# A change to a kernel

A Trainium2 kernel in raw Bass. Each change is traced through the code before it is run; then its result is given, and at the end why.

## The inputs

From the reference program:

~~~python
D_MODEL = 1024
BATCH = 1
SEQ = 256
DEPTH = 2
CHUNK = 64
D_FF = 4096
LN_EPS = 1e-5
NORM_EPS = 1e-6
H_A = 4
DK_A = 128
DV_A = 128
CONV_K = 4
A_QK = H_A * DK_A
A_V = H_A * DV_A
H_B = 4
D_B = 128
B_PREV = 8
REL_CLIP = 128
B_W = H_B * D_B
H_C = 8
HKV_C = 2
G_C = H_C // HKV_C
D_C = 64
WINDOW = 128
C_PREV = WINDOW // CHUNK
C_Q = H_C * D_C
C_KV = HKV_C * D_C
N_BRANCH = 3
IN_SPLITS = (A_QK, A_QK, A_V, H_A, H_A, A_V, B_W, B_W, B_W, C_Q, C_KV, C_KV)
D_IN = sum(IN_SPLITS)
N_EVEN = (DEPTH + 1) // 2
N_ODD = DEPTH // 2
EPS = 1e-6
ROPE_THETA = 10000.0
D_FF_2 = -(-(8 * D_MODEL) // (3 * 256)) * 256
CONV_WIDTH = D_MODEL // 2
POOL_WIDTH = D_MODEL - CONV_WIDTH
POOL_WINDOWS = (2, 4, 8, 16)
POOL_GROUP = POOL_WIDTH // len(POOL_WINDOWS)
SHORT_CONV_K = 3
EVEN_IN = 3 * CONV_WIDTH + POOL_WIDTH
HEAD_DIM = 64
NSA_WIDTH = D_MODEL // 2
NSA_HEADS = NSA_WIDTH // HEAD_DIM
NSA_KV_GROUPS = 2
GROUP_SIZE = NSA_HEADS // NSA_KV_GROUPS
KV_WIDTH = NSA_KV_GROUPS * HEAD_DIM
def setup_inputs(seed=0):
    out = dict(first_inputs(seed))
    for name, value in second_inputs(seed + 1).items():
        if name != "x":
            out[name + "_2"] = value
    return out
def setup_inputs(seed=0):
    import zlib
    import numpy as np
    out = dict(_drawn_inputs(seed))
    spreads = {}
    factors = {'b_in': 8.0,
     'a_log': 3.249,
     'gdn_norm_g': 8.0,
     'rel_bias': 8.0,
     'sinks': 8.0,
     'b_gate': 8.0,
     'q_norm_2': 8.0,
     'k_norm_2': 8.0,
     'cmp_pos_2': 6.027,
     'conf_dw_b_2': 7.311,
     'conf_ln_g_2': 4.925,
     'conf_ln_b_2': 8.0}
    for name, (base, spread) in spreads.items():
        noise = np.random.default_rng([zlib.crc32(name.encode()), seed]).standard_normal(out[name].shape)
        drawn = base * np.exp(spread * noise) if base else spread * noise
        out[name] = jnp.asarray(drawn.astype(out[name].dtype))
    for name, factor in factors.items():
        out[name] = (out[name] * factor).astype(out[name].dtype)
    return out
~~~

## The kernel

This version passes the check below. Parts that the changes do not touch are left out, as marked.

~~~python
# ... lines 1 to 4 stand in the diff
ALU = mybir.AluOpType
ACT = mybir.ActivationFunctionType
AX = mybir.AxisListType.X
F = mybir.dt.float32
R = mybir.dt.float32r
P = 128
T = 256
D = 1024
K = 1024
# ... lines 14 to 31 left out
C_CNT = C_SIN + 2 * 32
# ... lines 33 to 36 left out
def shape_constants():
    i = np.arange(P)[:, None]
    j = np.arange(P)[None, :]
    same = i // 64 == j // 64
# ... lines 41 to 57 left out
    before = np.where((i >= 64) & (j < 64), -NEG, abs(P + i - j))
# ... lines 59 to 66 left out
    seen = (n[None, :] < 15) & (n[None, :] * 16 + 31 <= pos[:, None])
    inv = 1.0 / (10000.0 ** (np.arange(0, 64, 2, dtype=np.float32) / np.float32(64)))
    ang = pos[:, None].astype(np.float32) * inv[None, :].astype(np.float32)
    for at, table in ((C_CM1, seen.astype(np.float32)), (C_CMB, np.where(seen, 0.0, NEG)),
                      (C_COS, np.cos(ang)), (C_SIN, np.sin(ang))):
        for t in range(2):
            out[:, at + 32 * t:at + 32 * t + 32] = table[t * P:(t + 1) * P]
    for g, w in enumerate((2, 4, 8, 16)):
        out[:, C_CNT + 16 * g:C_CNT + 16 * g + 16] = 1.0 / np.minimum(np.arange(16) + 1, w)
# ... lines 76 to 81 stand in the diff
    return slice(t * P, t * P + P)
def bcast(ap, *shape):
    return ap.to_broadcast(list(shape))
def over(ap, n):
    return ap.unsqueeze(2).to_broadcast([ap.shape[0], ap.shape[1], n])
def heads(ap, n):
    return ap.unsqueeze(1).to_broadcast([ap.shape[0], n, ap.shape[1]])
def flat(v):
    return v.rearrange("(r p) -> r p", p=P)
# ... lines 91 to 93 left out
    def up(self, *events, by=1):
        self.count += by
        for event in events:
            self.value[event] = self.count
        return self.handle, by
# ... lines 99 to 127 left out
        self.n, self.emptied, self.full = n, emptied, ("bank", use)
# ... lines 129 to 136 left out
        self.slots, self.after = [slot], after
        self.h, self.l = self.hi_out, self.lo_out = [self.part(v) for v in slot]
    def place_mixed(self, slot, after, mixed):
        self.slots, self.after, self.mixed = self.slots + [slot], self.after + after, mixed
# ... lines 141 to 144 left out
class Tiles:
    def __init__(self, nc, a, ctx):
# ... lines 147 to 160 left out
        self.PS = ctx.enter_context(nc.psum_tensor("PS", [P, 8, 512], F))
# ... lines 162 to 167 left out
        def at(kb, name, shape, dt=F):
# ... lines 169 to 183 left out
        self.more_slots = [tuple(at(72 + 8.125 * n + 4.0625 * m, f"W{'HL'[m]}{SPL + n}", [P, KU, UW], R) for m in range(2))
# ... lines 185 to 204 left out
    def mixer1_tiles(self, at):
# ... lines 206 to 226 left out
        self.W = {n: at(4 * i, f"g{n}", [P, 8, P]) for i, n in enumerate(("KBE", "VBT", "KDC", "UU"))}
        self.W["WT"] = at(16, "gWT", [P, 2, 8, 64])
        for i, some in enumerate((["DD", "MS0"], ["LL", "O0"], ["LT", "DS", "SSD"], ["QKD", "MS1", "O1"], ["AT"], ["BB"], ["BT"],
                                  ["PW", "BS"])):
            for n in some:
                self.W[n] = at(20 + 2 * i, f"g{n}", [P, 8, 64])
        self.WF = {n: self.W[n][:, :, :].rearrange("p h n -> p (h n)") for n in ("PW", "BB", "BT", "LT", "AT", "O0", "O1", "SSD")}
# ... lines 234 to 252 left out
    def odd_tiles(self, at):
# ... lines 254 to 282 left out
        self.MS = self.SX[:, 304:336]
    def vector_table(self):
        a = self.a
        groups = [[], [], []]
        for l in range(2):
            for key, c0, n in (("qb", 2056, 4), ("kb", 2568, 4), ("qc", 3592, 4), ("kc", 4104, 1),
                               ("qkv", 0, 12)):
                groups[0].append(((key, l), flat(a["b_in"][l, c0:c0 + n * P])))
# ... lines 291 to 338 left out
class Program:
# ... lines 340 to 342 left out
    def wait_ge(self, name, event):
        sig = self.s[name]
        value = sig.value[event] if self.counted else 0
        if self.passed.get(name, 0) < value:
            self.passed[name] = value
            self.e.wait_ge(sig.handle, value)
# ... lines 349 to 361 left out
    gd_flip = gd_flipped = gd_base = level_mask = level_first = level_mid = level_second = level_add = nothing
# ... lines 363 to 368 left out
class TensorProgram(Program):
    def emptied(self, b):
        self.wait_each(b.emptied)
# ... lines 372 to 393 left out
    def rows_part(self, u, k0, t, parts, x, first, last):
        k = self.k
        self.wait_ge("lo", u.n)
        for kk in range(u.nk):
            kt = k0 + kk
            self.wait_each(x.ready(kt, t))
            st, sp = first and kk == 0, last and kk == u.nk - 1
# ... lines 401 to 406 left out
        ended = ([u.used] if t == 1 else []) + ([bks[t].full for _, _, bks in parts] if last else [])
# ... lines 408 to 425 left out
    def seven_part(self, u, kt, hs, bks, qs, x, first, last):
# ... lines 427 to 437 left out
        if first:
            self.emptied(qs[0])
            self.emptied(qs[1])
        for b, c, (ah, al), (wh, wl), st, sp in ((qs[0], left, a11, b11, first, False), (bks[0], left, a12, b21, False, False),
                                                 (bks[0], right, s4, b22, False, False), (bks[1], left, a22, t4, False, False),
                                                 (qs[1], left, s1, t1, first, False), (qs[0], right, s2, t2, False, last),
                                                 (qs[1], right, s3, t3, False, last)):
# ... lines 445 to 448 left out
        ins.then_inc(*self.s["mm"].up(u.used, *([qs[0].full, qs[1].full] if last else [])))
# ... lines 450 to 544 left out
    def gd_rows(self, l, b):
# ... lines 546 to 548 left out
        for g in range(8):
            for r in HALVES:
                ins = self.e.matmul(k.PS[r, b.n, csl(g)], k.sc["GG"][r, g:g + 1].to_broadcast([64, 64]), k.cm["tri"][r, r],
# ... lines 552 to 560 left out
    def gd_products(self, l, j0, j1, b):
# ... lines 562 to 565 left out
        for g in range(8):
            for c, r in enumerate(HALVES):
                cols = slice(P * (g // 4) + 64 * c, P * (g // 4) + 64 * c + 64)
                ins = self.e.matmul(k.PS[r, b.n, csl(g)], k.QX[:, j0 + g % 4, cols], k.QX[:, j1 + g % 4, cols],
                                    start=True, stop=True)
        ins.then_inc(*self.s["mm"].up(b.full))
    def gd_flip(self, l, n, b):
        k = self.k
        self.wait_ge("gdn_v", (l, n))
        self.emptied(b)
        for g in range(8):
            for r in HALVES:
                ins = self.e.matmul(k.PS[r, b.n, csl(g)], k.W[n][r, g, :], k.ident[r, r], start=True, stop=True)
        ins.then_inc(*self.s["mm"].up(b.full))
    def level_first(self, l, n, b):
        k = self.k
# ... lines 582 to 606 stand in the diff
        self.wait_ge("gdn_v", (l, "vbt", 1))
        for t in range(2):
            self.emptied(ub[t])
            for h in range(4):
                for r in HALVES:
                    ins = self.e.matmul(k.PS[r, ub[t].n, tsl(h)], k.W["BT"][r, 4 * t + h, :], k.W["VBT"][r, 4 * t + h, :],
                                        start=True, stop=True)
            ins.then_inc(*self.s["mm"].up(ub[t].full))
        for b in wb:
            self.emptied(b)
        for g in range(8):
            for c, r in enumerate(HALVES):
                ins = self.e.matmul(k.PS[:, wb[c].n, csl(g)], k.W["KBE"][r, g, :], k.W["BT"][r, g, :], start=True, stop=True)
        ins.then_inc(*self.s["mm"].up(wb[0].full, wb[1].full))
    def gd_state(self, l, t, c, b, ba):
        k = self.k
        r = HALVES[c]
# ... lines 624 to 626 left out
        for h in range(4):
            ins = self.e.matmul(k.PS[r, b.n, tsl(h)], k.W["WT"][:, c, 4 * t + h, :], k.SS[:, tsl(h)], start=True, stop=True)
# ... lines 629 to 634 left out
    def gd_out(self, l, t, c, bb, b):
        k = self.k
        r = HALVES[c]
        first = t == 0 and c == 0
        if first:
# ... lines 640 to 642 left out
        def new(h):
            return k.W["UU"][r, h, :] if first else k.VN[r, tsl(h)]
        if b is not None:
            self.emptied(b)
            for h in range(4):
                ins = self.e.matmul(k.PS[:, b.n, tsl(h)], k.W["KDC"][r, 4 * t + h, :], new(h), start=True, stop=True)
            ins.then_inc(*self.s["mm"].up(b.full))
        self.wait_ge("gdn_a", (l, "AT"))
        if c == 0:
            self.emptied(bb)
        for h in range(4):
            ins = self.e.matmul(k.PS[r, bb.n, tsl(h)], k.W["AT"][r, 4 * t + h, :], new(h), start=True, stop=True)
        ins.then_inc(*self.s["mm"].up((l, "out", 2 * t + c), *([bb.full] if c == 1 else [])))
# ... lines 656 to 669 left out
    def conv_taps4(self, j, p, b):
# ... lines 671 to 675 left out
        for q in range(4):
            r = slice(32 * q, 32 * q + 32)
            c0 = j % 2 * T
            ins = self.e.matmul(k.PS[r, b.n, c0:c0 + T], k.DG[p // 4][:, p % 4, q, :], k.Z4[:, 4 * j + q, p:p + T],
# ... lines 680 to 690 left out
    def cmp_hidden(self, b):
# ... lines 692 to 696 left out
        for j in range(16):
            for n, r in enumerate(HALVES):
# ... lines 699 to 720 left out
    def cmp_out(self, b):
# ... lines 722 to 725 left out
        for n in range(2):
            for g in range(2):
                for m in range(2):
                    c0 = (2 * n + g) * 64
                    ins = self.e.matmul(k.PS[:, b.n, c0:c0 + 64], k.GH[:, m, 2 * n + g].rearrange("p c n -> p (c n)"),
# ... lines 731 to 760 left out
    def odd_scores(self, I, bb):
# ... lines 762 to 765 left out
        for b in bb:
            self.emptied(b)
        for some in ([[(0, 0), (0, 1)], [(1, 0), (1, 1)]] if t else [[(0, 0)], [(0, 1)], [(1, 0)], [(1, 1)]]):
            for x, n in some:
                h = I.hs[n]
                ins = self.e.matmul(I.score(bb, x, n), k.QTT[I.rows(h), h // 2, tsl(t)],
                                    k.KTT[I.rows(h), 2 * x + h // 4, 0:nk], start=True, stop=True, skip_group_check=True)
        ins.then_inc(*self.s["mm"].up(*[b.full for b in bb]))
# ... lines 774 to 780 left out
    def odd_out(self, I, b):
# ... lines 782 to 788 left out
        for part, n in ([(part, n) for part in parts for n in range(2)] if t else
                        [(part, n) for n in range(2) for part in parts]):
            h = I.hs[n]
            if part is None:
# ... lines 793 to 796 left out
            ins = self.e.matmul(I.out(b, n), v, p, start=part == (0, 0), stop=part is None, skip_group_check=True)
# ... lines 798 to 812 left out
class ScalarProgram(Program):
# ... lines 814 to 819 left out
    def cut(self, u):
# ... lines 821 to 824 left out
        if u.seven:
            self.wait_ge("mix", (u.n, "t4"))
            self.e.activation(u.hi_out, raw, ACT.Copy).then_inc(*self.s["hi"].up((u.n, "w")))
            self.e.activation(u.h2, u.mixed.rearrange("p k n -> p (k n)"), ACT.Copy).then_inc(*self.s["hi"].up(u.n))
            return
        self.e.activation(u.hi_out, raw, ACT.Copy).then_inc(*self.s["hi"].up(u.n))
    def turn_split(self, b, hi, lo, event):
        n = hi.shape[1]
        self.wait_ge("mm", b.full)
        self.e.activation(hi, self.k.PS[:, b.n, 0:n * P].rearrange("p (k n) -> p k n", k=n),
                          ACT.Copy).then_inc(*self.s["turn_hi"].up(event))
# ... lines 836 to 842 left out
    def rms_stats(self, seq, t, rg, x_half):
        k = self.k
        o = 40 + 2 * t
        first, second = k.ST[:, o:o + 1], k.ST[:, o + 1:o + 2]
        self.wait_each(x_half[0])
        self.e.activation(k.HN[:, t, 0:512], k.X[:, t, 0:512], ACT.Square,
                          accum_out=first).then_inc(*self.s["rms_a"].up((seq, t, "sq0")))
        self.wait_ge("const_v", "eps")
        self.wait_ge("rms_a", (seq, t, "sq0"))
        self.e.activation(first, first, ACT.Identity, bias=k.eps[1e-6],
# ... lines 853 to 858 left out
        self.e.activation(second, second, ACT.Sqrt, bias=first, scale=1.0 / D).then_inc(*self.s["rms_a"].up((seq, t, "root")))
    def half_sum(self, f, seq, sl, n, part, j, b, free):
        self.wait_each(free)
        self.wait_ge("mm", b.full)
        self.e.activation(f[2 + part][:, n, j * T:j * T + T], self.k.PS[:, b.n, 0:T],
                          ACT.Copy).then_inc(*self.s["ffn_a"].up((seq, sl, n, part, j)))
# ... lines 865 to 867 left out
    def hidden_split(self, f, seq, sl, n, event):
        kt = 4 * sl + 2 * n
        self.wait_ge("ffn_v", (seq, sl, n))
        self.e.activation(f[0][:, kt:kt + 2, :], f[3][:, n, :].rearrange("p (k n) -> p k n", k=2),
                          ACT.Copy).then_inc(*self.s["turn_hi"].up(event))
    def seven_split(self, f, hs, seq, sl, n, event):
        self.wait_ge("ffn_v", (seq, sl, n, "s4"))
        w = hs[0].shape[1]
        self.e.activation(hs[0], f[2][:, n, 0:w * P].rearrange("p (k n) -> p k n", k=w), ACT.Copy).then_inc(*self.s["turn_hi"].up(event))
    def seven_ends(self, seq, half, qs, q, scale, x_ready):
        self.wait_ge("mm", qs[0].full)
        self.e.activation(q, self.k.PS[:, qs[0].n, 0:256], ACT.Copy).then_inc(*self.s["ffn_a"].up((seq, "q1", half)))
# ... lines 880 to 883 left out
    def softmax_exp(self, A):
        k = self.k
        if A.sink is not None:
# ... lines 887 to 893 left out
    def att_turned(self, A, b):
        n = len(A.blocks) * P
        self.wait_ge("mm", b.full)
        self.e.activation(A.pt[:, 0:n], self.k.PS[:, b.n, 0:n], ACT.Copy).then_inc(*self.s["att_a"].up((A.id, "pt")))
    def out_hi(self, event, b, nt, t0, t, hi, lo, rows=slice(0, P)):
        src = self.k.PS[rows, b.n, 0:nt * P].rearrange("p (k n) -> p k n", k=nt)
        self.wait_ge("mm", b.full)
        self.e.activation(hi[rows, t0:t0 + nt, tsl(t)], src, ACT.Copy).then_inc(*self.s["turn_hi"].up(event))
# ... lines 902 to 921 left out
    def conv_first(self, l, j):
        k = self.k
        self.wait_ge("proj_a", (l, "q", j))
        self.e.activation(k.QX[:, j, :], k.QP[:, j, 3:259], ACT.Copy,
# ... lines 926 to 938 left out
        self.wait_ge("gdn_v", (l, "diag", 4))
        self.wait_ge("const_v", "eps")
        self.e.activation(k.NR, k.NR, ACT.Sqrt, bias=k.eps[1e-6]).then_inc(*self.s["gdn_a"].up((l, "rs")))
    def gd_decay(self, l, b):
        k = self.k
        self.wait_ge("gdn_v", (l, "dm"))
        self.e.activation(k.W["DD"], k.W["DD"], ACT.Exp).then_inc(*self.s["gdn_a"].up((l, "dd")))
    def gd_flipped(self, l, n, to, b):
        k = self.k
        self.wait_ge("mm", b.full)
        self.e.activation(k.WF[to], k.PS[:, b.n, :], ACT.Copy).then_inc(*self.s["gdn_a"].up((l, to)))
# ... lines 950 to 956 stand in the diff
            self.wait_ge("mm", ub[t].full)
            self.e.activation(k.W["UU"][:, 4 * t:4 * t + 4, :], k.PS[:, ub[t].n, :].rearrange("p (h n) -> p h n", h=4),
                              ACT.Copy).then_inc(*self.s["gdn_a"].up((l, "uu", t)))
        for c in range(2):
            self.wait_ge("mm", wb[c].full)
            self.e.activation(k.W["WT"][:, c], k.PS[:, wb[c].n, :].rearrange("p (g n) -> p g n", g=8),
                              ACT.Copy).then_inc(*self.s["gdn_a"].up((l, "wt", c)))
    def gd_sum(self, l, t, ba, bb):
        k = self.k
        self.wait_ge("gdn_v", (l, "o", t))
        for h in range(4):
            ins = self.e.activation(k.WF["PW"][:, tsl(h)], k.WF[f"O{t}"][:, tsl(h)], ACT.Square,
# ... lines 969 to 985 left out
    def mixed(self, g, b):
        k = self.k
        self.wait_ge("mm", b.full)
        self.e.activation(k.YTH[:, 4 + g, :], k.PS[:, b.n, 0:T], ACT.Copy,
                          scale=k.vec["pool_scale"][:, g:g + 1]).then_inc(*self.s["even_a"].up(("yh", 4 + g)))
    def even_values(self, t, b):
        k = self.k
        self.wait_ge("mm", b.full)
        self.e.activation(k.RV[:, t, :], k.PS[:, b.n, :], ACT.Copy).then_inc(*self.s["even_a"].up(("rv", t)))
    def channels(self, t, b):
# ... lines 996 to 998 left out
        self.e.activation(k.VP[:, :, 16 + t * P:16 + t * P + P], k.PS[:, b.n, :].rearrange("p (k n) -> p k n", k=4),
                          ACT.Copy).then_inc(*self.s["even_a"].up(("vp", t)))
    def even_part(self, part, j, b):
        k = self.k
        if part == 1:
            self.wait_ge("mm", b.full)
            self.e.activation(k.CG[:, j, :], k.PS[:, b.n, 0:T], ACT.Copy).then_inc(*self.s["even_a"].up(("cg", j)))
        if part == 0:
            self.wait_ge("even_v", ("y", j))
            self.e.activation(k.YTH[:, j, :], k.YC[:, j, :], ACT.Copy).then_inc(*self.s["even_a"].up(("yh", j)))
    def odd_kv(self, t, b):
# ... lines 1010 to 1012 left out
        self.e.activation(k.RT[t][:, 12:14, :], pv[:, 0], ACT.Copy)
        self.e.activation(k.VV[:, 2, t, :], k.PS[:, b.n, 128:256], ACT.Copy)
        self.e.activation(k.RT[t][:, 8:10, :], pv[:, 2], ACT.Copy)
        self.e.activation(k.VV[:, 0, t, :], k.PS[:, b.n, 384:512], ACT.Copy).then_inc(*self.s["odd_a"].up(("kv", t)))
    def odd_win(self, t, b):
        k = self.k
        self.wait_ge("mm", b.full)
        self.e.activation(k.RT[t][:, 10:12, :], k.PS[:, b.n, 0:128].rearrange("p (g d) -> p g d", d=64), ACT.Copy)
        self.e.activation(k.VV[:, 1, t, :], k.PS[:, b.n, 128:256], ACT.Copy)
        self.e.activation(k.SX[:, 256 + 24 * t:280 + 24 * t], k.PS[:, b.n, 256:280],
                          ACT.Sigmoid).then_inc(*self.s["odd_a"].up(("win", t), ("vv", t)))
    def rotate_norms(self, kind, h0, h1):
        k = self.k
        ms = k.MS[:, 0:24].rearrange("p (t h) -> p t h", t=2)[:, :, h0:h1]
# ... lines 1027 to 1044 left out
    def odd_q(self, t, b):
        k = self.k
        self.wait_ge("mm", b.full)
        self.e.activation(k.RT[t][:, 0:8, :], k.PS[:, b.n, :].rearrange("p (h d) -> p h d", d=64),
                          ACT.Copy).then_inc(*self.s["odd_a"].up(("rq", t)))
# ... lines 1050 to 1053 left out
    def cmp_turn(self, b):
        k = self.k
        self.wait_ge("mm", b.full)
        for m in range(2):
            self.e.activation(k.GH[:, m], k.PS[:, b.n, tsl(m)].rearrange("p (g i) -> p g i", g=4)
                              .unsqueeze(2).to_broadcast([P, 4, 4, 32]), ACT.Copy).then_inc(*self.s["odd_a"].up(("gh", m)))
    def features(self, kind, t, b):
# ... lines 1061 to 1063 left out
        self.e.activation(dst[:, :, tsl(t)], k.PS[:, b.n, :].rearrange("p (k n) -> p k n", k=4),
                          ACT.Copy).then_inc(*self.s["odd_a"].up(("qkt", kind, t)))
    def cmp_out(self, b):
# ... lines 1067 to 1069 left out
        for i in range(4):
            r = slice(32 * i, 32 * i + 32)
            self.e.activation(k.VCB[r, i], k.PS[r, b.n, 128:256].rearrange("p (g d) -> p g d", g=2),
                              ACT.Copy).then_inc(*self.s["odd_a"].up(("vcb", i)))
        kr = k.PS[:, b.n, 0:128].rearrange("p (g d) -> p g d", g=2)
        ms = k.MS[:, 24:26]
# ... lines 1076 to 1079 left out
    def cmp_keys(self, b):
        k = self.k
        self.wait_ge("mm", b.full)
        self.e.activation(k.KCT, k.PS[:, b.n, 0:256].rearrange("p (g n) -> p g n", g=2)[:, :, 0:32],
                          ACT.Copy).then_inc(*self.s["odd_a"].up("kct"))
# ... lines 1085 to 1088 left out
    def cmp_probs_turn(self, b):
        k = self.k
        self.wait_ge("mm", b.full)
        self.e.activation(k.PTC, k.PS[:, b.n, :].rearrange("p (m n) -> p m n", m=4), ACT.Copy).then_inc(*self.s["odd_a"].up("ptc"))
    def odd_turn(self, I, i, blocks, b):
        k = self.k
        c0 = i * 512
        self.wait_ge("mm", b.full)
        self.e.activation(I.pt[:, c0:c0 + 512], k.PS[:, b.n, :], ACT.Copy).then_inc(*self.s["odd_a"].up((I.id, "pt", i)))
# ... lines 1098 to 1104 left out
    def conf_back(self, t, b):
# ... lines 1106 to 1112 left out
        self.e.activation(k.OTH[:, 4:8, tsl(t)], k.ZS[:, :, tsl(t)], ACT.Copy).then_inc(*self.s["turn_hi"].up(("conf", t)))
class VectorProgram(Program):
# ... lines 1115 to 1126 left out
        up = self.s["mix"].up
# ... lines 1128 to 1146 left out
    def vectors(self, g, b):
        k = self.k
        r, c0 = k.staged[g]
        self.wait_ge("mm", b.full)
        self.e.tensor_copy(k.VEC[:, c0:c0 + r], k.PS[:, b.n, 0:r]).then_inc(*self.s["vec"].up(g))
# ... lines 1152 to 1218 left out
        up = self.s["ffn_v"].up
# ... lines 1220 to 1233 left out
    def seven_ends(self, seq, half, qs, q, scale, x_ready):
        k = self.k
        up = self.s["ffn_v"].up
        c0 = 512 * half
        q5, q6, q7 = k.PS[:, qs[1].n, 0:256], k.PS[:, qs[0].n, 256:512], k.PS[:, qs[1].n, 256:512]
        x11, x12, x21, x22 = [k.X[:, t, c:c + 256] for t in range(2) for c in (c0, c0 + 256)]
# ... lines 1240 to 1296 left out
    def z_inputs(self, l, t, b0, b1):
        k = self.k
        self.wait_ge("mm", b1.full)
        self.wait_ge("d_bias0", (l, "za"))
        self.e.tensor_tensor(k.Z[:, t, 256:512], k.PS[:, b1.n, 0:256], k.GB[:, 0, 264:520], ALU.add)
# ... lines 1302 to 1318 left out
    def softmax_max(self, A):
        if A.sink is not None:
# ... lines 1321 to 1330 left out
    def softmax_end(self, A):
        self.wait_ge("att_a", (A.id, "exp"))
        if A.sink is not None:
# ... lines 1334 to 1346 left out
        up = self.s["gdn_v"].up
# ... lines 1348 to 1360 left out
        up = self.s["gdn_v"].up
# ... lines 1362 to 1373 left out
        up = self.s["gdn_v"].up
# ... lines 1375 to 1405 left out
    def gd_diag(self, l, j0, n, b):
        k = self.k
        self.wait_ge("mm", b.full)
        self.e.tensor_tensor(k.W[n], k.PS[:, b.n, :].rearrange("p (g n) -> p g n", g=8), heads(k.half["ident"], 8),
                             ALU.mult).then_inc(*self.s["gdn_v"].up((l, "square", j0)))
        self.wait_ge("gdn_v", (l, "square", j0))
        self.e.tensor_reduce(k.NR[:, 2 * j0:2 * j0 + 8], k.W[n], AX, ALU.add).then_inc(*self.s["gdn_v"].up((l, "diag", j0)))
    def gd_factors(self, l, free):
        k = self.k
        up = self.s["gdn_v"].up
# ... lines 1416 to 1420 left out
        self.e.tensor_tensor(tok["B1"], k.sc["BE"], kn, ALU.mult).then_inc(*up((l, "b1")))
        self.e.tensor_scalar(tok["RQ"], qn, 128.0 ** -0.5, None, ALU.mult).then_inc(*up((l, "rq")))
        self.wait_ge("gdn_v", (l, "b1"))
        self.e.tensor_tensor(tok["B2"], tok["B1"], kn, ALU.mult).then_inc(*up((l, "b2")))
        self.wait_ge("gdn_v", (l, "rq"))
        self.e.tensor_tensor(tok["RQ2"], tok["RQ"], tok["RQ"], ALU.mult).then_inc(*up((l, "rq2")))
        self.wait_ge("gdn_v", (l, "b2"))
        self.wait_ge("gdn_a", (l, "ex"))
        self.e.tensor_tensor(tok["B3"], tok["B2"], k.EX[:, 0:8], ALU.mult).then_inc(*up((l, "b3")))
    def gd_decay(self, l, b):
# ... lines 1431 to 1433 left out
        self.e.scalar_tensor_tensor(out=k.W["DD"], in0=k.PS[:, b.n, :].rearrange("p (g n) -> p g n", g=8), scalar=-1.0,
# ... lines 1435 to 1437 left out
        self.e.tensor_tensor(k.W["DD"], k.W["DD"], heads(k.half["decay"], 8),
                             ALU.add).then_inc(*self.s["gdn_v"].up((l, "dm")))
    def gd_keys(self, l, t, b):
# ... lines 1441 to 1445 left out
        self.e.tensor_tensor(k.W["KBE"][:, g4, :], kv, over(k.tok["B3"][:, g4], P), ALU.mult)
        self.e.tensor_tensor(k.W["KDC"][:, g4, :], kv, over(k.EX[:, 8 + 4 * t:12 + 4 * t], P),
                             ALU.mult).then_inc(*self.s["gdn_v"].up((l, "kdc", t)))
    def gd_values(self, l, t, b):
# ... lines 1450 to 1452 left out
        self.wait_ge("gdn_v", (l, "b1"))
        self.e.tensor_tensor(k.W["VBT"][:, g4, :], k.PS[:, b.n, :].rearrange("p (h n) -> p h n", h=4),
                             over(k.tok["B1"][:, g4], P), ALU.mult).then_inc(*self.s["gdn_v"].up((l, "vbt", t)))
    def gd_lower(self, l, b1):
        k = self.k
        kk = k.PS[:, b1.n, :].rearrange("p (g n) -> p g n", g=8)
        self.wait_ge("gdn_a", (l, "dd"))
        self.wait_ge("gdn_g", (l, "bs"))
        self.e.tensor_tensor(k.W["DS"], k.W["DD"], k.W["BS"], ALU.mult).then_inc(*self.s["gdn_v"].up((l, "ds")))
        self.wait_ge("gdn_v", (l, "ds"))
        self.wait_ge("mm", b1.full)
        self.e.tensor_tensor(k.W["LL"], kk, k.W["DS"], ALU.mult).then_inc(*self.s["gdn_v"].up((l, "LL")))
    def gd_attend(self, l, b):
# ... lines 1466 to 1468 left out
        self.e.tensor_tensor(k.W["QKD"], k.PS[:, b.n, :].rearrange("p (g n) -> p g n", g=8), k.W["DD"],
                             ALU.mult).then_inc(*self.s["gdn_v"].up((l, "QKD")))
    def gd_base(self, l, n, src):
        k = self.k
        to, mask = {"bb": ("BB", "m1"), "bt": ("BT", "t1")}[n]
        self.wait_ge("gdn_v", (l, "LL"))
        if n == "bt":
            self.wait_ge("gdn_a", (l, "LT"))
        self.e.scalar_tensor_tensor(out=k.W[to], in0=k.W[src], scalar=-1.0, in1=heads(k.half[mask], 8), op0=ALU.mult,
                                    op1=ALU.mult).then_inc(*self.s["gdn_v"].up((l, n, "masked")))
        self.wait_ge("gdn_v", (l, n, "masked"))
        self.e.tensor_tensor(k.W[to], k.W[to], heads(k.half["ident"], 8), ALU.add).then_inc(*self.s["gdn_v"].up((l, n, 0)))
    def level_add(self, l, n, b1, b2):
        k = self.k
        if b1 is not None:
            self.wait_ge("mm", b1.full)
# ... lines 1485 to 1492 stand in the diff
        self.wait_ge("mm", b.full)
        self.wait_ge("gdn_a", (l, "uu", t))
        self.e.scalar_tensor_tensor(out=k.VN[r, :].rearrange("p (h n) -> p h n", h=4),
                                    in0=k.PS[r, b.n, :].rearrange("p (h n) -> p h n", h=4), scalar=-1.0,
                                    in1=k.W["UU"][r, 4 * t:4 * t + 4, :], op0=ALU.mult,
                                    op1=ALU.add).then_inc(*self.s["gdn_v"].up((l, "vn", 2 * t + c)))
    def gd_update(self, l, t, c, b):
        k = self.k
# ... lines 1501 to 1503 left out
        else:
            self.wait_ge("mm", (l, "seen", 2 * t + c))
            self.wait_ge("gdn_g", (l, "ssd", 2 * t + c))
            ins = self.e.tensor_tensor(k.SS, k.PS[:, b.n, :], k.WF["SSD"], ALU.add)
        ins.then_inc(*self.s["gdn_v"].up((l, "state", 2 * t + c)))
    def gd_sum(self, l, t, ba, bb):
        k = self.k
        o = k.WF[f"O{t}"]
        self.wait_ge("mm", bb.full)
        r = slice(0, P) if t else HALVES[1]
        if t == 0:
            self.e.tensor_copy(o[0:64, :], k.PS[0:64, bb.n, :])
# ... lines 1516 to 1519 left out
        self.e.tensor_tensor(o[r, :], k.PS[r, bb.n, :], o[r, :], ALU.add).then_inc(*self.s["gdn_v"].up((l, "o", t)))
    def gd_norm(self, l, t):
        k = self.k
        up = self.s["gdn_v"].up
        g4 = slice(4 * t, 4 * t + 4)
        v, o = k.tok["RT"][:, g4], k.WF[f"O{t}"]
# ... lines 1526 to 1568 left out
    def pooled(self, g):
# ... lines 1570 to 1582 left out
        c0 = C_CNT + 16 * g
# ... lines 1584 to 1587 left out
        self.e.tensor_tensor(k.PL[:, g, 0:16], cur[:, 16:32], k.CO[:, c0:c0 + 16],
# ... lines 1589 to 1625 left out
    def rotate_norms(self, kind, h0, h1):
        k = self.k
        up = self.s["odd_v"].up
        ms = k.MS[:, 0:24].rearrange("p (t h) -> p t h", t=2)[:, :, h0:h1]
# ... lines 1630 to 1645 left out
        up = self.s["odd_v"].up
# ... lines 1647 to 1680 left out
    def cmp_norm(self, b):
        k = self.k
        up = self.s["odd_v"].up
        kr = k.PS[:, b.n, 0:128].rearrange("p (g d) -> p g d", g=2)
        ms, kn = k.MS[:, 24:26], k.KCN[:, :, 0, :]
# ... lines 1686 to 1698 left out
        up = self.s["odd_v"].up
# ... lines 1700 to 1713 left out
        up = self.s["odd_v"].up
# ... lines 1715 to 1735 left out
    def odd_max(self, I, bb):
        k = self.k
        self.wait_ge("d_const", "landed")
        for i, (A, b) in enumerate(zip(I.views, bb)):
# ... lines 1740 to 1770 left out
        up = self.s["odd_v"].up
# ... lines 1772 to 1785 left out
class GpsimdProgram(Program):
# ... lines 1787 to 1840 left out
    def gd_factors(self, l, free):
        k = self.k
        self.wait_ge("gdn_v", (l, "b2"))
        self.wait_each(free)
        self.e.tensor_tensor(k.W["BS"], over(k.tok["B2"], 64), heads(k.half["strict"], 8),
                             ALU.mult).then_inc(*self.s["gdn_g"].up((l, "bs")))
    def level_mask(self, l, n, sz):
# ... lines 1848 to 1850 left out
        if n:
            self.wait_ge("mm", (l, "first", n - 1))
        self.e.tensor_tensor(k.W[f"MS{n % 2}"], k.W["LT"], heads(k.half[f"t{sz}"], 8),
                             ALU.mult).then_inc(*self.s["gdn_g"].up((l, "ms", n)))
    def gd_state(self, l, t, c, b, ba):
# ... lines 1856 to 1859 left out
        self.e.tensor_tensor(k.WF["SSD"].rearrange("p (h n) -> p h n", h=4), k.SS.rearrange("p (h n) -> p h n", h=4),
# ... lines 1861 to 1959 left out
class SyncProgram(Program):
# ... lines 1961 to 1965 left out
    def load(self, u, before):
        if before is not None:
# ... lines 1968 to 1981 left out
class Item:
# ... lines 1983 to 1988 left out
        self.at = [k.SX[:, o + 2 * i:o + 2 * i + 20] for i in range(2)]
# ... lines 1990 to 1992 left out
    def score(self, bb, x, n):
        c0 = x * self.nk if self.t else (2 * x + n) * P
        return self.k.PS[:, bb[n if self.t else 0].n, c0:c0 + self.nk]
# ... lines 1996 to 1999 left out
def wsrc(w, k0, nk, c0, nc_):
    return w[k0 * P:(k0 + nk) * P, c0:c0 + nc_].rearrange("(k p) n -> p k n", p=P)
# ... lines 2002 to 2004 left out
class Walk:
# ... lines 2006 to 2011 left out
        self.more = False
# ... lines 2013 to 2018 left out
    def load(self, n):
        if self.units is None or n >= len(self.units) or n in self.loaded:
# ... lines 2021 to 2023 left out
    def cut(self, n):
        if self.units is None or n >= len(self.units) or n in self.cuts:
# ... lines 2026 to 2028 left out
        if len(some) < (2 if u.seven else 1) or u.seven and self.mix_free is None:
# ... lines 2030 to 2038 left out
        if n + 1 < len(self.units) and self.units[n + 1].seven and n + 1 in self.loaded and self.mix_free is not None:
# ... lines 2040 to 2048 left out
    def take(self, src, seven=0):
        n = self.taken
        self.taken += 1
        if self.units is None:
# ... lines 2053 to 2061 left out
    def ahead(self, count, n=None):
        n = self.taken if n is None else n
# ... lines 2064 to 2067 left out
    def free(self, u):
        if self.units is not None:
# ... lines 2070 to 2075 left out
        self.more = False
        self.slots = [s for s in self.slots if s[0] not in self.k.more_slots]
    def bank(self):
        n, emptied = self.banks.pop(0)
        self.uses += 1
        return Bank(n, self.uses, emptied)
    def drop(self, b, *events):
        self.banks.append((b.n, list(events)))
# ... lines 2084 to 2118 left out
    def rows(self, w, nk, c0, parts, x, order=None, first_n=2, last_n=2):
# ... lines 2120 to 2127 left out
        for size in sizes:
            held = [(k0, self.take(wsrc(w, k0, min(KU, nk - k0), c0, wide))) for k0 in k0s[g:g + size]]
# ... lines 2130 to 2138 left out
    def cols(self, w, c0, nt, bks, x, steps=1):
        for k0 in range(0, 8, KU):
            u = self.take(wsrc(w, k0, KU, c0, nt * P))
# ... lines 2142 to 2146 left out
    def tiles(self, w, c0, bks, x):
        held = [(k0, self.take(wsrc(w, k0, 4, c0, 256))) for k0 in (0, 4)]
# ... lines 2149 to 2155 left out
    def down(self, w, nk, half, bks, qs, x, hs, last_n, ends):
# ... lines 2157 to 2167 left out
        first, done = True, 0
        for group in groups:
# ... lines 2170 to 2180 left out
            for t in range(2):
                for m, (k0, u) in enumerate(held):
                    if m == (len(held) - 1 if t == 0 else min(1, len(held) - 1)):
                        self.late()
                    self.e.rows_part(u, k0, t, [(0, 512, bks)], x, first and m == 0, group is late and m == len(held) - 1)
# ... lines 2186 to 2188 left out
            first = False
    def out_rows(self, w, nk, x, scale, ln, order=None, first_n=2, hs=None):
# ... lines 2191 to 2215 left out
        if hs:
            self.xt_until = self.taken + nk // KU * 2 - last_n
            qs = [self.bank(), self.bank()]
            yield from self.down(w, nk, 0, bks, qs, x, hs, 2, ends(0, qs))
        else:
            yield from self.rows(w, nk, 0, [(0, 512, bks)], x, order, first_n=first_n)
# ... lines 2222 to 2259 left out
    def ffn(self, wg, wu, wd, cg, cu, nf, scale, ln):
# ... lines 2261 to 2288 left out
        def group(sl, n):
            for part, (wm, c0) in enumerate(((wg, cg), (wu, cu))):
                bks = [self.bank(), self.bank()]
                for m, _ in enumerate(self.tiles(wm, c0 + 512 * sl + 256 * n, bks, self.x)):
# ... lines 2293 to 2318 left out
        self.slots += [(slot, [("mm", self.last_tile)]) for slot in k.xt_slots]
# ... lines 2320 to 2341 left out
    def attend(self, gens, fill):
        live, n = [], 0
        while gens or live:
# ... lines 2345 to 2347 left out
            live = [g for g in live if next(g, self) is not self]
# ... lines 2349 to 2422 left out
    def mixer1(self, l):
# ... lines 2424 to 2432 left out
        for part, c0 in enumerate((2056, 2568)):
            bks = [self.bank() for _ in range(4)]
            run(self.cols(w_in, c0, 4, bks, self.x))
# ... lines 2436 to 2464 left out
        def ending(gen, last, act):
            for n, _ in enumerate(gen):
                if n == last:
                    act()
                yield
        def inputs_a():
            for part in (0, 1, None, 2):
                if part is None:
                    b0, b1 = [self.bank(), self.bank()], [self.bank(), self.bank()]
                    def inputs_z():
                        for t in range(2):
                            e.z_inputs(l, t, b0[t], b1[t])
                            self.drop(b1[t], ("proj_v", (l, "z", t)))
                            self.drop(b0[t], ("proj_v", (l, "ba", t)))
                    yield from ending(self.rows(w_in, 8, 1536, [(0, 264, b0), (264, 256, b1)], self.x), 7, inputs_z)
# ... lines 2480 to 2482 left out
                yield from self.cols(w_in, 512 * part, 4, bks, self.x, steps=2)
# ... lines 2484 to 2514 left out
        def branch(i, n, x):
            for half in range(2):
                g = [self.bank(), self.bank()]
                yield from self.rows(a["w_gate"][l], 8, n * D + half * 512, [(0, 512, g)], self.x)
# ... lines 2519 to 2522 left out
                yield from self.rows(a[f"w_br_{i}"][l], 4, half * 512, [(0, 512, y)], x)
# ... lines 2524 to 2530 left out
        def others():
            yield from branch("b", 1, Operand(*k.OH["b"], lambda kt, t: done["b"]))
# ... lines 2533 to 2536 left out
            for half in range(2):
                g = [self.bank(), self.bank()]
                yield from self.rows(a["w_gate"][l], 8, half * 512, [(0, 512, g)], self.x)
# ... lines 2540 to 2565 left out
    def delta(self, l, fill, ot, free):
# ... lines 2567 to 2575 left out
        b1, b = self.bank(), self.bank()
        e.gd_products(l, 4, 4, b1)
        e.gd_diag(l, 4, "DS", b1)
# ... lines 2579 to 2583 left out
        b2, bk = self.bank(), [self.bank(), self.bank()]
        e.gd_products(l, 0, 4, b2)
# ... lines 2586 to 2588 left out
        e.gd_lower(l, b1)
        self.drop(b1, ("gdn_v", (l, "LL")))
        e.gd_attend(l, b2)
        self.drop(b2, ("gdn_v", (l, "QKD")))
        e.gd_base(l, "bb", "LL")
        fill(3)
        b1, b2 = self.bank(), self.bank()
        e.gd_flip(l, "LL", b1)
        e.gd_flipped(l, "LL", "LT", b1)
        self.drop(b1, ("gdn_a", (l, "LT")))
        e.gd_flip(l, "QKD", b2)
        e.gd_flipped(l, "QKD", "AT", b2)
        self.drop(b2, ("gdn_a", (l, "AT")))
        e.gd_keys(l, 0, bk[0])
        self.drop(bk[0], ("gdn_v", (l, "kdc", 0)))
        e.gd_base(l, "bt", "LT")
        fill(2)
        e.gd_keys(l, 1, bk[1])
        self.drop(bk[1], ("gdn_v", (l, "kdc", 1)))
        for t in range(2):
            b = self.bank()
            e.gd_turn(l, 8, t, b)
            e.gd_values(l, t, b)
            self.drop(b, ("gdn_v", (l, "vbt", t)))
        fill(2)
        for n, sz in enumerate((2, 4, 8, 16, 32)):
            e.level_mask(l, n, sz)
            b = self.bank()
            e.level_first(l, n, b)
            fill(2)
            e.level_mid(l, n, b)
            self.drop(b, ("gdn_a", (l, "pw", n)))
            b1 = self.bank() if sz < 32 else None
            b2 = self.bank()
            e.level_second(l, n, b1, b2)
            e.level_add(l, n, b1, b2)
            if b1 is not None:
                self.drop(b1, ("gdn_v", (l, "bb", n + 1)))
            self.drop(b2, ("gdn_v", (l, "bt", n + 1)))
            fill(2)
        ub, wb = [self.bank(), self.bank()], [self.bank(), self.bank()]
        e.gd_apply(l, ub, wb)
        e.gd_applied(l, ub, wb)
        for n in range(2):
            self.drop(ub[n], ("gdn_a", (l, "uu", n)))
        for n in range(2):
            self.drop(wb[n], ("gdn_a", (l, "wt", n)))
        fill(4)
        for t in range(2):
            bb = self.bank()
            ba = None
            for c in range(2):
# ... lines 2641 to 2651 left out
                e.gd_out(l, t, c, bb, b)
# ... lines 2653 to 2656 left out
            e.gd_sum(l, t, ba, bb)
            self.drop(ba, ("gdn_v", (l, "of", t)))
            self.drop(bb, ("gdn_v", (l, "o", t)))
        e.gd_norm(l, 1)
        ot[0] = self.turn_hl(lambda i: k.WF["O0"][:, tsl(i)], 4, 0, *k.OH["a"], 0, [[("gdn_v", (l, "gated", 0))]])
        fill(4)
        ot[1] = self.turn_hl(lambda i: k.WF["O1"][:, tsl(i)], 4, 1, *k.OH["a"], 0, [[("gdn_v", (l, "gated", 1))]])
# ... lines 2664 to 2700 left out
    def mixer_odd(self):
# ... lines 2702 to 2712 left out
        def project(c0, wd, first_n=2):
            bks = [self.bank(), self.bank()]
            run(self.rows(w, 8, c0, [(0, wd, bks)], self.x, first_n=first_n))
# ... lines 2716 to 2802 left out
        def item(n, t, hs):
# ... lines 2804 to 2806 left out
            bb = [self.bank() for _ in range(t + 1)]
            e.odd_scores(I, bb)
            I.views = []
            for i, b in enumerate(bb):
# ... lines 2811 to 2816 left out
            e.odd_max(I, bb)
            yield
            for i, A in enumerate(I.views):
                e.softmax_exp(A)
                self.drop(bb[i], ("att_a", (A.id, "exp")))
# ... lines 2822 to 2886 left out
        up, conv, live, tick, ticks = upper(), convolve(), [], 0, 0
        outs = 0
        while gens or live or conv:
# ... lines 2890 to 2896 left out
            live = [g for g in live if next(g, self) is not self]
            if up:
                if next(up, self) is self:
                    up = None
            elif conv:
                for _ in range(2):
                    if conv and next(conv, self) is self:
# ... lines 2904 to 2910 left out
    def out_odd(self, x):
# ... lines 2912 to 2916 left out
        def part(half, t, u, k0, last):
            if (half, t) not in bks:
                bks[half, t] = self.bank()
            e.rows_part(u, k0, t, [(0, 512, {t: bks[half, t]})], x, k0 == 0, last)
# ... lines 2921 to 3023 left out
def kernel(**inputs):
    import numpy as _np
    import concourse.bacc as _bacc
    from concourse import mybir as _mybir
    from concourse.bass_utils import run_bass_kernel_spmd as _run
# ... lines 3029 to 3038 left out
~~~

## The check

Each version is built for the chip and then run in the instruction-level simulator with its race detector on. The run must end, and the outputs must be finite and agree with the reference within bounds. A version can fail by a data race, a semaphore race, a deadlock, NaN or inf, wrong values, a read of memory that it has not written, or a refusal by the build. The simulator fills memory that was never written with NaN and refuses most reads of bytes that still belong to an earlier tile.

## Change 1, to the kernel above

~~~diff
--- before.py
+++ after.py
@@ -1,4 +1,5 @@
 from contextlib import ExitStack
+from itertools import product
 import numpy as np
 import concourse.bass as bass
 from concourse import mybir
@@ -76,6 +77,8 @@
     out[:, C_QUAD:C_QUAD + 32] = i % 32 == np.arange(32)[None, :]
     return out
 HALVES = [slice(0, 64), slice(64, P)]
+CROSSED = [(HALVES[0], HALVES[1]), (HALVES[1], HALVES[0])]
+QUADRANTS = [(r, r) for r in HALVES] + CROSSED
 def csl(g):
     return slice(g * 64, g * 64 + 64)
 def tsl(t):
@@ -582,25 +585,28 @@
         self.wait_ge("gdn_g", (l, "ms", n))
         self.wait_ge("gdn_v", (l, "bb", n))
         self.emptied(b)
-        for g in range(8):
-            for r in HALVES:
-                ins = self.e.matmul(k.PS[r, b.n, csl(g)], k.W[f"MS{n % 2}"][r, g, :], k.W["BB"][r, g, :], start=True, stop=True)
+        for g, (r, to) in product(range(4), QUADRANTS):
+            g = g if r is to else g + 4
+            ins = self.e.matmul(k.PS[to, b.n, csl(g)], k.W[f"MS{n % 2}"][r, g, :], k.W["BB"][r, g, :], start=True, stop=True)
         ins.then_inc(*self.s["mm"].up(b.full, (l, "first", n)))
     def level_second(self, l, n, b1, b2):
         k = self.k
         self.wait_ge("gdn_a", (l, "pw", n))
         self.wait_ge("gdn_v", (l, "bt", n))
-        if b1 is not None:
-            self.emptied(b1)
-            for g in range(8):
-                for r in HALVES:
-                    ins = self.e.matmul(k.PS[r, b1.n, csl(g)], k.W["BT"][r, g, :], k.W["PW"][r, g, :], start=True, stop=True)
-            ins.then_inc(*self.s["mm"].up(b1.full))
         self.emptied(b2)
-        for g in range(8):
-            for r in HALVES:
-                ins = self.e.matmul(k.PS[r, b2.n, csl(g)], k.W["PW"][r, g, :], k.W["BT"][r, g, :], start=True, stop=True)
-        ins.then_inc(*self.s["mm"].up(b2.full))
+        if b1 is None:
+            for g, (r, to) in product(range(4), QUADRANTS):
+                g = g if r is to else g + 4
+                ins = self.e.matmul(k.PS[to, b2.n, csl(g)], k.W["PW"][r, g, :], k.W["BT"][r, g, :], start=True, stop=True)
+            ins.then_inc(*self.s["mm"].up(b2.full))
+            return
+        self.emptied(b1)
+        for g, (r, to) in product(range(8), QUADRANTS):
+            if r is to:
+                ins = self.e.matmul(k.PS[to, b1.n, csl(g)], k.W["BT"][r, g, :], k.W["PW"][r, g, :], start=True, stop=True)
+            else:
+                ins = self.e.matmul(k.PS[to, b2.n, csl(g)], k.W["PW"][r, g, :], k.W["BT"][r, g, :], start=True, stop=True)
+        ins.then_inc(*self.s["mm"].up(b1.full, b2.full))
     def gd_apply(self, l, ub, wb):
         k = self.k
         self.wait_ge("gdn_v", (l, "bt", 5))
@@ -950,7 +956,10 @@
     def level_mid(self, l, n, b):
         k = self.k
         self.wait_ge("mm", b.full)
-        self.e.activation(k.WF["PW"], k.PS[:, b.n, :], ACT.Copy).then_inc(*self.s["gdn_a"].up((l, "pw", n)))
+        self.e.activation(k.WF["PW"][:, 0:256], k.PS[:, b.n, 0:256], ACT.Copy)
+        for r, to in CROSSED:
+            ins = self.e.activation(k.WF["PW"][r, 256:512], k.PS[to, b.n, 256:512], ACT.Copy)
+        ins.then_inc(*self.s["gdn_a"].up((l, "pw", n)))
     def gd_applied(self, l, ub, wb):
         k = self.k
         for t in range(2):
@@ -1485,8 +1494,14 @@
             self.e.scalar_tensor_tensor(out=k.WF["BB"], in0=k.PS[:, b1.n, :], scalar=-1.0, in1=k.WF["BB"], op0=ALU.mult,
                                         op1=ALU.add).then_inc(*self.s["gdn_v"].up((l, "bb", n + 1)))
         self.wait_ge("mm", b2.full)
-        self.e.scalar_tensor_tensor(out=k.WF["BT"], in0=k.PS[:, b2.n, :], scalar=-1.0, in1=k.WF["BT"], op0=ALU.mult,
-                                    op1=ALU.add).then_inc(*self.s["gdn_v"].up((l, "bt", n + 1)))
+        c0 = 0 if b1 is not None else 256
+        if c0:
+            self.e.scalar_tensor_tensor(out=k.WF["BT"][:, 0:c0], in0=k.PS[:, b2.n, 0:c0], scalar=-1.0, in1=k.WF["BT"][:, 0:c0],
+                                        op0=ALU.mult, op1=ALU.add)
+        for r, to in CROSSED:
+            ins = self.e.scalar_tensor_tensor(out=k.WF["BT"][r, c0:512], in0=k.PS[to, b2.n, c0:512], scalar=-1.0,
+                                              in1=k.WF["BT"][r, c0:512], op0=ALU.mult, op1=ALU.add)
+        ins.then_inc(*self.s["gdn_v"].up((l, "bt", n + 1)))
     def gd_new(self, l, t, c, b):
         k = self.k
         r = HALVES[c]
~~~

### Trace

1. Hunks in order.
- Imports and constants: `product`; `CROSSED` = (0:64→64:128), (64:128→0:64); `QUADRANTS` = two straight pairs, then `CROSSED`.
- `level_first`: groups 0-3 go straight into bank `b`, groups 4-7 go to the opposite partition half. Signal `mm` unchanged.
- `level_second`: `emptied(b2)` moves first. With `b1 is None`, the layout of `level_first` goes into `b2`. Otherwise straight products go into `b1`, crossed products into `b2`, interleaved, with one increment for both `full` events.
- `level_mid`: one ScalarE copy becomes three, writing `PW`; `gdn_a` is incremented on the last.
- `level_add`: the `BT` update becomes two or three VectorE instructions; `gdn_v` is incremented on the last.

2. Does `r is to` hold where intended? `[(r, r) for r in HALVES]` pairs one object with itself, so it is true. `CROSSED` pairs two different slice objects, so it is false.

3. `level_first` by hand, written as read rows → PSUM partitions, columns.
- Trip 1: g=0, 0:64 → 0:64, columns 0:64.
- Trip 2: g=0, 64:128 → 64:128, columns 0:64.
- Trip 3: g becomes 4, 0:64 → 64:128, columns 256:320.
- Trip 4: `product` rebinds g=0, so g becomes 4 again, 64:128 → 0:64, columns 256:320.
- Trip 11: g=2+4=6, 0:64 → 64:128, columns 384:448.
- Trip 16: g=7, 64:128 → 0:64, columns 448:512.
Sixteen matmuls cover 128 partitions × 512 columns once each. Every one has `start=True, stop=True`, so cleared written-bits harm no partial sum.

4. Does `level_mid` undo the crossing? `PW[:, 0:256]` takes groups 0-3 straight. `PW[0:64, 256:512]` takes `PS[64:128, ...]`, which holds the products of rows 0:64 (trip 3). `PW[64:128, 256:512]` takes `PS[0:64, ...]`. All of `PW` is written, with the old contents. The three copies write disjoint regions, all behind `wait_ge("mm", b.full)`. ScalarE's queue is strict FIFO. Whether the last copy's completion implies that of the first two, the Trainium skill does not say; this stays a small open risk.

5. `level_second` for n=0..3: per g, (0:64→0:64, `b1`), (64:128→64:128, `b1`), (0:64→64:128, `b2`), (64:128→0:64, `b2`). Over g=0..7 both banks are filled. `level_add` has c0=0 and updates `BT[r, 0:512]` from `PS[to, b2.n, 0:512]`, which matches. For n=4, `b1` is None and c0=256: columns 0:256 straight, 256:512 crossed, the layout of step 3. Values agree in both branches.

6. Waits that moved. `emptied(b1)` and `emptied(b2)` both precede the first matmul. The old separate `b1.full` increment is gone; `up(b1.full, b2.full)` gives both events one count, and `wait_ge` reads `sig.value[event]`, so the numbers follow. Matmuls complete in program order, so the last one's increment covers all 32. Can the earlier `emptied(b2)` deadlock? `b2` carries events from a `drop` made earlier in the walk, and TensorE formerly waited for them with only the `b1` matmuls in between, on which no earlier event depends. No cycle arises.

7. Does the `BT` update overtake TensorE's reads of `BT`, or `PW` get rewritten early? `wait_ge("mm", b2.full)` follows every matmul that reads `BT`. The next `level_mid` waits for the next `b.full`, which TensorE raises after this `level_second`. Both are ordered. The split `BT` instructions touch disjoint regions, so no read-after-write lies between them.

8. Are the crossed operands legal? The matmul's row position comes from the start of `lhsT`/`rhs` (equal, both `r`), and the column position from the output start; all are 0 or 64. In `scalar_tensor_tensor`, `in0` is in PSUM and `in1` in SBUF, the scalar is an immediate, so only one SBUF input exists and neither the refusal nor the hang rule for two SBUF inputs applies. For the copies whose input starts at partition 64 and output at 0, over 64 partitions, the Trainium skill gives no explicit ruling; a refusal remains possible at low weight.

9. Do different row tiles now write one bank × quadrant with nothing between them? Before the change, rows 0:64 always wrote partitions 0:64 and rows 64:128 wrote 64:128, so each quadrant of a bank had a single row tile. In `level_first` now: trip 2 is row tile 64, column tile 64, writing quadrants 2-3 of bank `b`; trip 3 is row tile 0, column tile 64, writing quadrants 2-3 of the same bank. Trip 1 (row tile 0) and trip 4 (row tile 64) share quadrants 0-1, and so do trip 4 and trip 5 (g=1, row tile 0), back to back.

10. What orders them? Only queue order: the loop holds no wait, and the single `then_inc` sits on trip 16. The Trainium skill, "TensorE: Matmul & The Clock Gate", states that matmuls at different tile positions run concurrently, starting about 4 ns apart, even though they start and end in program order. Trips 1-4 occupy four distinct 64×64 array tiles, so they overlap. The Trainium skill, "PSUM — Partial Sum Buffer", states that different row tiles may not access one bank at once, that software must synchronise them, and that such writes of one tiling mode into one bank × quadrant raise the collision error from four fp32 columns upward. These matmuls write 64 columns each. Disjoint columns (0:64 against 256:320) do not help. This is a PSUM bank conflict.

11. Does the unchanged code show the constraint being kept? In `gd_apply`, `k.PS[:, wb[c].n, csl(g)]` spans all 128 partitions from row tile `HALVES[c]`, and each c has its own bank. That is the separation which `level_first` now lacks.

12. The same question for `level_second`. With `b1` present: in `b1`, quadrants 0-1 see only row tile 0 and quadrants 2-3 only row tile 64; in `b2`, quadrants 2-3 see only row tile 0 and quadrants 0-1 only row tile 64. Each bank × quadrant keeps one row tile, so this branch is clean. With `b1 is None` (n=4) all four pairs go into `b2`, and the conflict of step 9 recurs.

13. Weighing. Values, coverage, semaphore counts and bank releases hold. The conflict in `level_first` is structural: it stands in the instruction stream at n=0 of layer 0, between trips 2 and 3, on every schedule, and repeats at each level and in the last `level_second`. The completion question of step 4 comes later and is only possible; a build refusal of the cross-half copies would come earlier but has little support. The version should pass only if the detector treats queue order as sufficient between row tiles. The forecast is a data race in the form of a PSUM bank conflict.

Verdict before the run: it fails with a data race (chance of passing: 36 in 100).

### Result

The version failed with a data race.

~~~text
PsumBankConflict: PSUM bank conflict (core 0): PE WRITE(PS) and the earlier PE WRITE(PS) both use PSUM bank 1, partitions 64-95, and nothing orders them: the earlier instruction is PE instruction #2595 and engine PE is only synchronized with PE instructions through #2561. PSUM collision: two Tensor Engine matmuls from different row tiles (stationary operands at SBUF partitions 64 and 0, tiling mode 64x64) write the same PSUM bank quadrant (partitions 64-127 and 64-127) without ordering. The PE array runs different row tiles of one tiling mode concurrently; on trn2 this is NRT error 1004 (PSUM_COLLISION) at 4 or more fp32 columns per matmul and silently wrong sums at 1-2 columns.
Prior Instruction I-13531 :  PE Matmult out=[dt.float32@PS_set+262656:[[4096, 64], [1, 64]]] in=[dt.float32@gBB_132_set+32768:[[512, 64], [1, 64]], dt.float32@gMS0_122_set+32768:[[512, 64], [1, 64]]] start_tensor_calc=True stop_tensor_calc=True tile_size=(64, 64) tile_position=(64, 64) 
Current Instruction I-13532 :  PE Matmult out=[dt.float32@PS_set+262912:[[4096, 64], [1, 64]]] in=[dt.float32@gBB_132_set+256:[[512, 64], [1, 64]], dt.float32@gMS0_122_set+256:[[512, 64], [1, 64]]] start_tensor_calc=True stop_tensor_calc=True tile_size=(64, 64) tile_position=(0, 64) 
~~~

## Trying a fix

Steps 9, 10 and 12 found it: PE writes I-13531 and I-13532 are trips 2 and 3 of `level_first`, row tiles 64 and 0, both in bank 1, partitions 64-127. Crossed products need their own bank there and in the last `level_second`.

~~~diff
--- before.py
+++ after.py
@@ -581,13 +581,14 @@
                 ins = self.e.matmul(k.PS[r, b.n, csl(g)], k.W[n][r, g, :], k.ident[r, r], start=True, stop=True)
         ins.then_inc(*self.s["mm"].up(b.full))
-    def level_first(self, l, n, b):
+    def level_first(self, l, n, b, b2):
         k = self.k
         self.wait_ge("gdn_g", (l, "ms", n))
         self.wait_ge("gdn_v", (l, "bb", n))
         self.emptied(b)
+        self.emptied(b2)
         for g, (r, to) in product(range(4), QUADRANTS):
-            g = g if r is to else g + 4
-            ins = self.e.matmul(k.PS[to, b.n, csl(g)], k.W[f"MS{n % 2}"][r, g, :], k.W["BB"][r, g, :], start=True, stop=True)
-        ins.then_inc(*self.s["mm"].up(b.full, (l, "first", n)))
+            g, at = (g, b) if r is to else (g + 4, b2)
+            ins = self.e.matmul(k.PS[to, at.n, csl(g)], k.W[f"MS{n % 2}"][r, g, :], k.W["BB"][r, g, :], start=True, stop=True)
+        ins.then_inc(*self.s["mm"].up(b.full, b2.full, (l, "first", n)))
     def level_second(self, l, n, b1, b2):
         k = self.k
@@ -595,11 +596,11 @@
         self.wait_ge("gdn_v", (l, "bt", n))
         self.emptied(b2)
-        if b1 is None:
+        self.emptied(b1)
+        if n == 4:
             for g, (r, to) in product(range(4), QUADRANTS):
-                g = g if r is to else g + 4
-                ins = self.e.matmul(k.PS[to, b2.n, csl(g)], k.W["PW"][r, g, :], k.W["BT"][r, g, :], start=True, stop=True)
-            ins.then_inc(*self.s["mm"].up(b2.full))
+                g, at = (g, b1) if r is to else (g + 4, b2)
+                ins = self.e.matmul(k.PS[to, at.n, csl(g)], k.W["PW"][r, g, :], k.W["BT"][r, g, :], start=True, stop=True)
+            ins.then_inc(*self.s["mm"].up(b1.full, b2.full))
             return
-        self.emptied(b1)
         for g, (r, to) in product(range(8), QUADRANTS):
             if r is to:
@@ -954,10 +955,10 @@
         self.wait_ge("mm", b.full)
         self.e.activation(k.WF[to], k.PS[:, b.n, :], ACT.Copy).then_inc(*self.s["gdn_a"].up((l, to)))
-    def level_mid(self, l, n, b):
+    def level_mid(self, l, n, b, b2):
         k = self.k
         self.wait_ge("mm", b.full)
         self.e.activation(k.WF["PW"][:, 0:256], k.PS[:, b.n, 0:256], ACT.Copy)
         for r, to in CROSSED:
-            ins = self.e.activation(k.WF["PW"][r, 256:512], k.PS[to, b.n, 256:512], ACT.Copy)
+            ins = self.e.activation(k.WF["PW"][r, 256:512], k.PS[to, b2.n, 256:512], ACT.Copy)
         ins.then_inc(*self.s["gdn_a"].up((l, "pw", n)))
     def gd_applied(self, l, ub, wb):
@@ -1490,12 +1491,12 @@
     def level_add(self, l, n, b1, b2):
         k = self.k
-        if b1 is not None:
+        if n < 4:
             self.wait_ge("mm", b1.full)
             self.e.scalar_tensor_tensor(out=k.WF["BB"], in0=k.PS[:, b1.n, :], scalar=-1.0, in1=k.WF["BB"], op0=ALU.mult,
                                         op1=ALU.add).then_inc(*self.s["gdn_v"].up((l, "bb", n + 1)))
         self.wait_ge("mm", b2.full)
-        c0 = 0 if b1 is not None else 256
+        c0 = 0 if n < 4 else 256
         if c0:
-            self.e.scalar_tensor_tensor(out=k.WF["BT"][:, 0:c0], in0=k.PS[:, b2.n, 0:c0], scalar=-1.0, in1=k.WF["BT"][:, 0:c0],
+            self.e.scalar_tensor_tensor(out=k.WF["BT"][:, 0:c0], in0=k.PS[:, b1.n, 0:c0], scalar=-1.0, in1=k.WF["BT"][:, 0:c0],
                                         op0=ALU.mult, op1=ALU.add)
         for r, to in CROSSED:
@@ -2629,15 +2630,14 @@
         for n, sz in enumerate((2, 4, 8, 16, 32)):
             e.level_mask(l, n, sz)
-            b = self.bank()
-            e.level_first(l, n, b)
+            b, b2 = self.bank(), self.bank()
+            e.level_first(l, n, b, b2)
             fill(2)
-            e.level_mid(l, n, b)
+            e.level_mid(l, n, b, b2)
             self.drop(b, ("gdn_a", (l, "pw", n)))
-            b1 = self.bank() if sz < 32 else None
-            b2 = self.bank()
+            self.drop(b2, ("gdn_a", (l, "pw", n)))
+            b1, b2 = self.bank(), self.bank()
             e.level_second(l, n, b1, b2)
             e.level_add(l, n, b1, b2)
-            if b1 is not None:
-                self.drop(b1, ("gdn_v", (l, "bb", n + 1)))
+            self.drop(b1, ("gdn_v", (l, "bb" if sz < 32 else "bt", n + 1)))
             self.drop(b2, ("gdn_v", (l, "bt", n + 1)))
             fill(2)
~~~

Each bank and quadrant now sees one row tile; readers take the crossed half from `b2`, and both banks are released after their reads. The new risk is the bank count: two banks, not one, are held over `fill(2)`. `gd_apply` takes four just after such a fill, so the filler likely leaves room. A changed bank rotation could also show a left-out slip, which weighs less. Chance of passing: 77 in 100.

The patched version passed the check.

The run confirms that one row tile per bank and quadrant passes, and that a second bank can be held over `fill(2)`; that room had been guessed from the four banks that `gd_apply` takes, because the filler code is left out. The patch cures the fault and keeps the crossed products, though it was not run on a chip. It gives up one bank per level during that fill and one in the last `level_second`. No run tested the hunk for the last `level_second` alone.

## Why change 1 failed

The deciding rule comes from the message and from the Trainium skill, "PSUM — Partial Sum Buffer": matmuls from different row tiles of one tiling mode must not write one bank × quadrant unordered, even at disjoint columns. Before the change, `k.PS[r, b.n, csl(g)]` gave each partition half a single row tile. The last `level_second` came later than the failing run reached.

On a chip. The skill page gives error 1004 for writes of 64 columns like these (not run).

The trace in hindsight. Steps 9 and 10 decided it and hold. The message settles step 13's doubt: the detector does not accept queue order between row tiles. The failing run also settles step 8's doubt, since the build accepted the cross-half copies. The patched version keeps the split copies with one final increment (step 4) and the interleaved branch of step 12, so the simulator accepts both; on a chip they were not run. Step 6's "No cycle arises" leaned partly on the left-out `fill` and `wait_each` code; no deadlock showed in the patched version, which has a different bank rotation.

To carry over. When a change alters which rows a matmul reads, or which bank or partitions it writes, list for each PSUM bank × quadrant the row tiles that write it between waits. More than one of one tiling mode needs a separate bank or quadrant, or a wait or an explicit drain, even at disjoint columns.
